# Two-layer trunk: chunked relative-bias attention, then forgetting attention with shared keys

A Trainium2 kernel in Tile, and a series of changes to it. Each change is traced through the code, then its result is given.

Each `unit` multiplies a transposed activation, held as `hi` and `lo` parts in `big` slots, by weight blocks that SP loads and ScalarE and VectorE split, and the two row tiles accumulate in PSUM. Sixteen groups of two heads run in each layer. The attention of a group is a generator, `side_a` or `side_b`, and `drive` advances it by the step tables between the weight blocks of the next units. The generators end by writing two heads of `oA` or `oB`, which the output projections `unit(oA)` and `unit(oB)` read at `k = 2b` and `2b + 1` in block `b`. Semaphores are derived from the order in which the code traces reads and writes, so a write must be traced before the reads that depend on it.

## The reference

~~~python
import jax, jax.numpy as jnp
from jax import lax
import numpy as np
D_MODEL = 2048
BATCH = 1
SEQ = 256
DEPTH = 2
CHUNK = 64
EXPAND = 2
D_INNER = EXPAND * D_MODEL
HEAD_DIM = 128
N_HEADS = D_INNER // HEAD_DIM
N_LEFT_CHUNKS = 8
BAND = (N_LEFT_CHUNKS + 1) * CHUNK
REL_CLIP = 256
N_REL = 2 * REL_CLIP + 1
Q_BLOCK = 128
N_A_LAYERS = DEPTH // 2
N_B_LAYERS = DEPTH - N_A_LAYERS
EPS = 1e-6
NEG_INF = -1e30
kernel_name = "yoco_chunked_relbias_forgetting_attn"
def rms_norm(x, g):
    xf = x.astype(jnp.float32)
    y = xf * lax.rsqrt(jnp.mean(xf * xf, axis=-1, keepdims=True) + EPS)
    return (y * g.astype(jnp.float32)).astype(x.dtype)
def split_heads(t):
    return t.reshape(t.shape[0], t.shape[1], N_HEADS, HEAD_DIM)
def chunked_relbias_attention(q, k, v, rel_bias):
    b, s = q.shape[0], q.shape[1]
    n_chunks = s // CHUNK
    pad = N_LEFT_CHUNKS * CHUNK
    k_pad = jnp.pad(k, ((0, 0), (pad, 0), (0, 0), (0, 0)))
    v_pad = jnp.pad(v, ((0, 0), (pad, 0), (0, 0), (0, 0)))
    qi = jnp.arange(CHUNK)[:, None]
    kj = jnp.arange(BAND)[None, :]
    rel_idx = jnp.clip(pad + qi - kj, -REL_CLIP, REL_CLIP) + REL_CLIP
    bias = rel_bias.astype(jnp.float32)[:, rel_idx]
    scale = HEAD_DIM ** -0.5
    band_pos = jnp.arange(BAND)
    def one_chunk(c):
        start = c * CHUNK
        q_c = lax.dynamic_slice_in_dim(q, start, CHUNK, axis=1)
        k_c = lax.dynamic_slice_in_dim(k_pad, start, BAND, axis=1)
        v_c = lax.dynamic_slice_in_dim(v_pad, start, BAND, axis=1)
        sc = jnp.einsum('bqhd,bkhd->bhqk', q_c, k_c).astype(jnp.float32) * scale + bias
        valid = (start + band_pos) >= pad
        sc = jnp.where(valid[None, None, None, :], sc, NEG_INF)
        p = jax.nn.softmax(sc, axis=-1).astype(v.dtype)
        return jnp.einsum('bhqk,bkhd->bqhd', p, v_c)
    out = lax.map(one_chunk, jnp.arange(n_chunks))
    return jnp.moveaxis(out, 0, 1).reshape(b, s, N_HEADS, HEAD_DIM)
def forgetting_attention(q, k, v, cum_logf_h):
    s = q.shape[1]
    scale = HEAD_DIM ** -0.5
    outs = []
    for i in range(s // Q_BLOCK):
        q0 = i * Q_BLOCK
        end = q0 + Q_BLOCK
        q_b = q[:, q0:end]
        k_b = k[:, :end]
        v_b = v[:, :end]
        sc = jnp.einsum('bqhd,bkhd->bhqk', q_b, k_b).astype(jnp.float32) * scale
        decay = cum_logf_h[:, :, q0:end, None] - cum_logf_h[:, :, None, :end]
        causal = (q0 + jnp.arange(Q_BLOCK))[:, None] >= jnp.arange(end)[None, :]
        sc = jnp.where(causal[None, None], sc + decay, NEG_INF)
        p = jax.nn.softmax(sc, axis=-1).astype(v.dtype)
        outs.append(jnp.einsum('bhqk,bkhd->bqhd', p, v_b))
    return jnp.concatenate(outs, axis=1)
def setup_inputs(seed: int = 0) -> dict:
    key = jax.random.key(seed)
    ks = jax.random.split(key, 16)
    f32 = jnp.float32
    d_scale = D_MODEL ** -0.5
    out_scale = 0.5 * D_INNER ** -0.5
    x = jax.random.normal(ks[0], (BATCH, SEQ, D_MODEL), f32)
    a_norm = 1.0 + 0.02 * jax.random.normal(ks[1], (N_A_LAYERS, D_MODEL), f32)
    a_w_in = d_scale * jax.random.normal(ks[2], (N_A_LAYERS, D_MODEL, 4 * D_INNER), f32)
    a_rel_bias = 0.1 * jax.random.normal(ks[3], (N_A_LAYERS, N_HEADS, N_REL), f32)
    a_w_out = out_scale * jax.random.normal(ks[4], (N_A_LAYERS, D_INNER, D_MODEL), f32)
    kv_norm = 1.0 + 0.02 * jax.random.normal(ks[5], (D_MODEL,), f32)
    kv_w = d_scale * jax.random.normal(ks[6], (D_MODEL, 2 * D_INNER), f32)
    f_w = d_scale * jax.random.normal(ks[7], (D_MODEL, N_HEADS), f32)
    f_b = jnp.linspace(1.0, 5.0, N_HEADS, dtype=f32) + 0.1 * jax.random.normal(ks[8], (N_HEADS,), f32)
    b_norm = 1.0 + 0.02 * jax.random.normal(ks[9], (N_B_LAYERS, D_MODEL), f32)
    b_w_in = d_scale * jax.random.normal(ks[10], (N_B_LAYERS, D_MODEL, 2 * D_INNER), f32)
    b_w_out = out_scale * jax.random.normal(ks[11], (N_B_LAYERS, D_INNER, D_MODEL), f32)
    final_norm = 1.0 + 0.02 * jax.random.normal(ks[12], (D_MODEL,), f32)
    return {"x": x, "a_norm": a_norm, "a_w_in": a_w_in, "a_rel_bias": a_rel_bias,
            "a_w_out": a_w_out, "kv_norm": kv_norm, "kv_w": kv_w, "f_w": f_w,
            "f_b": f_b, "b_norm": b_norm, "b_w_in": b_w_in, "b_w_out": b_w_out,
            "final_norm": final_norm}
def reference(x, a_norm, a_w_in, a_rel_bias, a_w_out, kv_norm, kv_w, f_w, f_b,
              b_norm, b_w_in, b_w_out, final_norm):
    b, s, _ = x.shape
    k_sh = v_sh = cum_logf_h = None
    for layer in range(DEPTH):
        if layer < N_A_LAYERS:
            h = rms_norm(x, a_norm[layer])
            q, k, v, g = jnp.split(h @ a_w_in[layer], 4, axis=-1)
            o = chunked_relbias_attention(split_heads(q), split_heads(k), split_heads(v),
                                          a_rel_bias[layer]).reshape(b, s, D_INNER)
            x = x + (o * jax.nn.silu(g)) @ a_w_out[layer]
        else:
            if layer == N_A_LAYERS:
                h_kv = rms_norm(x, kv_norm)
                k_s, v_s = jnp.split(h_kv @ kv_w, 2, axis=-1)
                k_sh, v_sh = split_heads(k_s), split_heads(v_s)
                logf = jax.nn.log_sigmoid((h_kv @ f_w + f_b).astype(jnp.float32))
                cum_logf_h = jnp.transpose(jnp.cumsum(logf, axis=1), (0, 2, 1))
            lb = layer - N_A_LAYERS
            h = rms_norm(x, b_norm[lb])
            q, g = jnp.split(h @ b_w_in[lb], 2, axis=-1)
            o = forgetting_attention(split_heads(q), k_sh, v_sh, cum_logf_h).reshape(b, s, D_INNER)
            x = x + (o * jax.nn.silu(g)) @ b_w_out[lb]
    return rms_norm(x, final_norm)
_drawn_inputs = setup_inputs
def setup_inputs(seed=0):
    import zlib
    import numpy as np
    out = dict(_drawn_inputs(seed))
    spreads = {}
    factors = {'a_norm': 8.0,
     'a_rel_bias': 8.0,
     'kv_norm': 8.0,
     'f_w': 2.932,
     'b_norm': 8.0,
     'final_norm': 2.903}
    for name, (base, spread) in spreads.items():
        noise = np.random.default_rng([zlib.crc32(name.encode()), seed]).standard_normal(out[name].shape)
        drawn = base * np.exp(spread * noise) if base else spread * noise
        out[name] = __import__('jax').numpy.asarray(drawn.astype(out[name].dtype))
    for name, factor in factors.items():
        out[name] = (out[name] * factor).astype(out[name].dtype)
    return out
~~~

## The kernel

This version passes the check below.

~~~python
import numpy as np
from contextlib import ExitStack
import concourse.bass as bass
import concourse.tile as tile
from concourse import mybir
from concourse.masks import make_identity
from concourse._compat import with_exitstack
F32 = mybir.dt.float32
F32R = mybir.dt.float32r
AF = mybir.ActivationFunctionType
OP = mybir.AluOpType
AX = mybir.AxisListType
P = 128
S = 256
NT = S // P
D = 2048
DI = 4096
H = 32
DH = 128
CHUNK = 64
REL = 256
NREL = 2 * REL + 1
EPS = 1e-6
NEG = -1e30
SCALE = DH ** -0.5
KD = D // P
KI = DI // P
HG = 2
NG = H // HG
GC = HG * DH
UN = 512
KB = 2
SQ = 32
RAW = 5
DEPTH = 2
LATE = 8
KEPT = 5
BIG = 8
TERMS = 8
QK_STEPS = {0: 1, 1: 1, 2: 1, 3: 1, 4: 1, 5: 1, 6: 1, 7: 1}
PV_STEPS = {0: 2, 1: 2, 2: 1, 3: 1, 5: 1, 6: 1, 7: 1}
B1_STEPS = {0: 1, 1: 1, 2: 1, 3: 1, 4: 1, 5: 1, 6: 1, 7: 1}
B2_STEPS = {0: 2, 1: 1, 3: 1, 4: 1, 5: 1, 6: 1}
BO_STEPS = {i: 1 for i in range(16)}
def r32(ap):
    return ap.bitcast(F32)
@with_exitstack
def trunk(ctx, tc, x, a_norm, a_w_in, a_rel, a_w_out, kv_norm, kv_w, f_w, f_b,
          b_norm, b_w_in, b_w_out, final_norm, out):
    nc = tc.nc
    pe, act, dve, pool, sp = nc.tensor, nc.scalar, nc.vector, nc.gpsimd, nc.sync
    const = ctx.enter_context(tc.tile_pool(name="const", bufs=1))
    big = ctx.enter_context(tc.tile_pool(name="big", bufs=16))
    stream = ctx.enter_context(tc.tile_pool(name="stream", bufs=3))
    att = ctx.enter_context(tc.tile_pool(name="att", bufs=1))
    small = ctx.enter_context(tc.tile_pool(name="small", bufs=2))
    ps_acc = ctx.enter_context(tc.tile_pool(name="ps_acc", bufs=4, space=bass.MemoryType.PSUM))
    ps_at = ctx.enter_context(tc.tile_pool(name="ps_at", bufs=4, space=bass.MemoryType.PSUM))
    dram = ctx.enter_context(tc.tile_pool(name="dram", bufs=1, space=bass.MemoryType.DRAM))
    def bank(name):
        return ps_at.tile([P, 512], F32, name=name, tag="at")
    def big_tile(shape, dt, name):
        return big.tile(shape, dt, name=name, tag="big")
    xf = x.rearrange("b (t p) d -> p (b t) d", p=P)
    of = out.rearrange("b (t p) d -> p (b t) d", p=P)
    ident = const.tile([P, P], F32, name="ident")
    make_identity(nc, ident)
    gain = const.tile([P, 3 * KD], F32, name="gain")
    warm = const.tile([P, 1], F32, name="warm")
    pool.memset(warm, 0.0)
    act.activation(warm, warm, AF.Exp)
    def load_gains(norms, k0, eng):
        n = len(norms) * KD
        grow = small.tile([2 * KD, P], F32, name=f"grow{k0}", tag="grow", bufs=1)
        for i, g in enumerate(norms):
            eng.dma_start(out=grow[i * KD:(i + 1) * KD, :], in_=g.rearrange("(k p) -> k p", p=P))
        ps = bank(f"gain_ps{k0}")
        pe.transpose(ps[:, :n], grow[:n], ident[:n, :n])
        dve.tensor_copy(gain[:, k0:k0 + n], ps[:, :n])
    load_gains([a_norm], 0, act)
    GA, GKV, GB = 0, KD, 2 * KD
    triu = const.tile([P, P], F32, name="triu")
    pool.memset(triu, 1.0)
    pool.affine_select(out=triu, in_=triu, compare_op=OP.is_ge, fill=0.0, base=0,
                       pattern=[[1, P]], channel_multiplier=-1)
    ones = const.tile([P, P], F32, name="ones")
    pool.memset(ones, 1.0)
    def rstd_of(ssq, name, n=NT):
        v = small.tile([P, n], F32, name=f"v_{name}", tag="rs_v")
        dve.tensor_scalar(v, ssq, 1.0 / D, EPS, op0=OP.mult, op1=OP.add)
        sd = small.tile([P, n], F32, name=f"sd_{name}", tag="rs_sd")
        act.activation(sd, v, AF.Sqrt)
        y = small.tile([P, n], F32, name=f"y_{name}", tag="rs_y")
        dve.reciprocal(y, sd)
        r = const.tile([P, n], F32, name=f"rstd_{name}")
        e = small.tile([P, n], F32, name=f"e_{name}", tag="rs_e")
        dve.tensor_mul(e, y, y)
        dve.tensor_mul(e, e, v)
        dve.tensor_scalar(e, e, -0.5, 1.5, op0=OP.mult, op1=OP.add)
        dve.tensor_mul(r, y, e)
        if n < NT:
            return r, None
        hr = const.tile([P, n], F32, name=f"half_{name}")
        dve.tensor_scalar(hr, r, 0.5, None, op0=OP.mult)
        return r, hr
    class Stat:
        def __init__(self, name, n):
            self.hi = [big_tile([P, BIG, S], F32R, name=f"{name}h{i}") for i in range(n // BIG)]
            self.lo = [big_tile([P, BIG, S], F32R, name=f"{name}l{i}") for i in range(n // BIG)]
        def h(self, k):
            return self.hi[k // BIG][:, k % BIG, :]
        def l(self, k):
            return self.lo[k // BIG][:, k % BIG, :]
    def split_x(dst, src_ps, k, g0):
        hi, lo = dst.h(k), dst.l(k)
        gk = gain[:, g0 + k:g0 + k + 1]
        act.activation(hi, src_ps, AF.Copy, scale=gk)
        dve.scalar_tensor_tensor(lo, src_ps, gk, r32(hi), op0=OP.mult, op1=OP.subtract)
    def x_to_T(src, k0, outs):
        for c in range(0, 4, 2):
            ps = bank(f"xT_{k0 + c}")
            for i in range(2):
                for t in range(NT):
                    pe.transpose(ps[:, i * S + t * P:i * S + (t + 1) * P],
                                 src[t][:, (c + i) * P:(c + i + 1) * P], ident)
            for i in range(2):
                for dst, g0 in outs:
                    split_x(dst, ps[:, i * S:(i + 1) * S], k0 + c + i, g0)
    def mm3(acc, lhs, k, t, hi, lo, nk):
        ts = slice(t * P, (t + 1) * P)
        pe.matmul(acc[t], lhs.h(k)[:, ts], hi, start=k == 0, stop=False)
        pe.matmul(acc[t], lhs.h(k)[:, ts], lo, start=False, stop=False)
        pe.matmul(acc[t], lhs.l(k)[:, ts], hi, start=False, stop=k == nk - 1)
    class Feed:
        def __init__(self, specs):
            self.todo = ((spec, b) for spec in specs for b in range(spec["nk"] // KB))
            self.ready = []
            self.loads = []
        def load(self):
            for spec, b in self.todo:
                raw = stream.tile([P, KB, UN], F32, name=f"{spec['name']}_raw{b}", tag="raw", bufs=RAW)
                width = UN // len(spec["segs"])
                wr = spec["w"].rearrange("(k p) c -> p k c", p=P)
                for i, c in enumerate(spec["segs"]):
                    sp.dma_start(out=raw[:, :, i * width:(i + 1) * width],
                                 in_=wr[:, b * KB:(b + 1) * KB, c:c + width])
                self.loads.append((spec, b, raw))
                return
        def prepare(self):
            self.load()
            if not self.loads:
                return
            spec, b, raw = self.loads.pop(0)
            nm, h = spec["name"], b - (spec["nk"] // KB - spec["late"])
            if 0 <= h < spec["kept"]:
                both = big_tile([P, 2, KB, UN], F32R, f"{nm}_keep{b}")
                hi, lo = both[:, 0], both[:, 1]
            else:
                hi = stream.tile([P, KB, UN], F32R, name=f"{nm}_hi{b}", tag="hi")
                lo = stream.tile([P, KB, UN], F32R, name=f"{nm}_lo{b}", tag="lo")
            act.activation(hi, raw, AF.Copy)
            self.split = dve.tensor_sub(lo, raw, r32(hi))
            self.ready.append((hi, lo))
        def get(self):
            while len(self.ready) <= DEPTH:
                n = len(self.ready)
                self.prepare()
                if len(self.ready) == n:
                    break
            return self.ready.pop(0)
    def spec(name, w, segs, nk, late=0, kept=0):
        return dict(name=name, w=w, segs=segs, nk=nk, late=late, kept=kept)
    specs = []
    for g in range(NG):
        specs.append(spec(f"aqk{g}", a_w_in, [g * GC, DI + g * GC], KD))
        specs.append(spec(f"avg{g}", a_w_in, [2 * DI + g * GC, 3 * DI + g * GC], KD))
    for u in range(4):
        specs.append(spec(f"ao{u}", a_w_out, [u * UN], KI))
    for g in range(NG):
        specs.append(spec(f"bkv{g}", kv_w, [g * GC, DI + g * GC], KD))
        specs.append(spec(f"bqg{g}", b_w_in, [g * GC, DI + g * GC], KD))
    for u in range(4):
        last = u == 3
        specs.append(spec(f"bo{u}", b_w_out, [u * UN], KI, LATE if last else 0, KEPT if last else 0))
    feed = Feed(specs)
    order = iter(specs)
    def unit(lhs):
        sp_ = next(order)
        nk, nb = sp_["nk"], sp_["nk"] // KB
        acc = [ps_acc.tile([P, UN], F32, name=f"{sp_['name']}_acc{t}", tag="acc") for t in range(NT)]
        held = []
        for b in range(nb):
            hi, lo = feed.get()
            hold = b >= nb - sp_["late"]
            if hold:
                held.append((b, hi, lo))
            for j in range(KB):
                for t in range(1 if hold else NT):
                    mm3(acc, lhs, b * KB + j, t, hi[:, j], lo[:, j], nk)
            yield acc
        for b, hi, lo in held:
            for j in range(KB):
                mm3(acc, lhs, b * KB + j, 1, hi[:, j], lo[:, j], nk)
    def flip(dst, src, i):
        for j in range(P // SQ):
            dve.transpose(dst[j * SQ:(j + 1) * SQ, ..., i * SQ:(i + 1) * SQ],
                          src[i * SQ:(i + 1) * SQ, ..., j * SQ:(j + 1) * SQ])
    def evac_scaled(acc, c0, c1, rs, dst):
        for t in range(NT):
            act.activation(dst[:, t], acc[t][:, c0:c1], AF.Copy, scale=rs[:, t:t + 1])
    def split(src, tag):
        hi = att.tile(list(src.shape), F32R, name=f"{tag}h", tag=f"{tag}h")
        act.activation(hi, src, AF.Copy)
        lo = att.tile(list(src.shape), F32R, name=f"{tag}l", tag=f"{tag}l")
        dve.tensor_sub(lo, src, r32(hi))
        return hi, lo
    def dot3(out_, a, b, stop=True):
        pe.matmul(out_, a[0], b[0], start=True, stop=False)
        pe.matmul(out_, a[0], b[1], start=False, stop=False)
        pe.matmul(out_, a[1], b[0], start=False, stop=stop)
    def attention(g, bias1, bias0, qkT, vg, half, ocat):
        kh, kl = split(qkT[:, HG:], "wide")
        qh, ql = split(qkT[:, :HG, P:], "q1")
        yield
        s1p = bank("s1p")[:, :].rearrange("p (i s) -> p i s", i=HG)
        s0p = bank("s0p")[:, :HG * P].rearrange("p (i s) -> p i s", i=HG)
        for i in range(HG):
            dot3(s1p[:, i], (qh[:, i], ql[:, i]), (kh[:, i], kl[:, i]))
        for i in range(HG):
            pe.matmul(s0p[:, i], qkT[:, i, :P], qkT[:, HG + i, :P], start=True, stop=True)
        s = att.tile([P, HG, 1 + NT, P], F32, name="s", tag="s")
        sv = s.rearrange("p i c k -> p i (c k)")
        nm = small.tile([P, NT, HG], F32, name="nm")
        sm = small.tile([P, NT, HG], F32, name="sm")
        for t, sp_, s_, bias in ((1, s1p, sv[:, :, P:], bias1), (0, s0p, sv[:, :, :P], bias0)):
            dve.scalar_tensor_tensor(s_, sp_, SCALE, bias, op0=OP.mult, op1=OP.add)
            dve.tensor_reduce(nm[:, t], s_, axis=AX.X, op=OP.max, negate=True)
            for i in range(HG):
                act.activation(s_[:, i], s_[:, i], AF.Exp, bias=nm[:, t, i:i + 1],
                               accum_out=sm[:, t, i:i + 1])
            yield
        pT = att.tile([P, HG, 1 + NT, P], F32, name="pT")
        for b in range(P // SQ):
            flip(pT, s, b)
            yield
        ph, pl = split(pT[:, :, :NT].rearrange("p i c q -> p i (c q)"), "wide")
        c = small.tile([P, NT, HG], F32, name="csc")
        dve.reciprocal(c, sm)
        dve.tensor_mul(c, c, half[:, :, None].to_broadcast([P, NT, HG]))
        (vh, vl, v1), gs = vg()
        op = bank("op").rearrange("p (i s) -> p i s", i=HG)
        for i in range(HG):
            cols = slice(i * DH, (i + 1) * DH)
            dot3(op[:, i], (vh[:, cols], vl[:, cols]), (ph[:, i], pl[:, i]), False)
            pe.matmul(op[:, i, P:], v1[:, cols], pT[:, i, NT], start=False, stop=True)
        for t in range(NT):
            for i in range(HG):
                cols = slice(i * DH, (i + 1) * DH)
                act.activation(gs[:, t, cols], gs[:, t, cols], AF.Copy, scale=c[:, t, i:i + 1])
        yield
        gT = att.tile([P, HG, NT, P], F32, name="gT", tag="s")
        gsv, gTv = gs.rearrange("p t (i d) -> p t i d", d=DH), gT.rearrange("p i t q -> p t i q")
        for b in range(P // SQ):
            flip(gTv, gsv, b)
            if b % 2:
                yield
        oT = att.tile([P, HG, S], F32, name="oT", tag="pT")
        dve.tensor_mul(oT, op, gT.rearrange("p i t q -> p i (t q)"))
        h0 = g * HG
        hi = ocat.hi[h0 // BIG][:, h0 % BIG:h0 % BIG + HG, :]
        lo = ocat.lo[h0 // BIG][:, h0 % BIG:h0 % BIG + HG, :]
        act.activation(hi, oT, AF.Copy)
        dve.tensor_sub(lo, oT, r32(hi))
        yield
    def v_split(acc, c0, rs):
        hi = att.tile([P, GC], F32R, name="vh")
        lo = att.tile([P, GC], F32R, name="vl")
        v1 = att.tile([P, GC], F32, name="v1")
        src = acc[0][:, c0:c0 + GC]
        act.activation(hi, src, AF.Copy, scale=rs[:, 0:1])
        dve.scalar_tensor_tensor(lo, src, rs[:, 0:1], r32(hi), op0=OP.mult, op1=OP.subtract)
        act.activation(v1, acc[1][:, c0:c0 + GC], AF.Copy, scale=rs[:, 1:2])
        return hi, lo, v1
    def flip_rows(qkT, rows_, c0, c1):
        dst = qkT[:, c0:c1].rearrange("p c (t q) -> p t c q", t=NT)
        src = rows_.rearrange("p t (c d) -> p t c d", d=DH)[:, :, c0:c1]
        for b in range(P // SQ):
            flip(dst, src, b)
            yield
    def rows(n, name):
        return att.tile([P, NT, n], F32, name=name, tag=name)
    def heads(name):
        return att.tile([P, 2 * HG, S], F32, name=name, tag="qkT")
    def gate_from(acc, c0, half):
        gs = att.tile([P, NT, GC], F32, name="gs")
        for t in range(NT):
            th = gs[:, t]
            act.activation(th, acc[t][:, c0:c0 + GC], AF.Tanh, scale=half[:, t:t + 1])
            dve.scalar_tensor_tensor(gs[:, t], th, 1.0, acc[t][:, c0:c0 + GC], op0=OP.add, op1=OP.mult)
        return gs
    xT = Stat("xT", KD)
    xs = [big_tile([P, D], F32, name=f"x{t}") for t in range(NT)]
    ssq = const.tile([P, NT, 4], F32, name="ssq")
    def load_x(q):
        cs = slice(q * UN, (q + 1) * UN)
        for t in range(NT):
            sp.dma_start(out=xs[t][:, cs], in_=xf[:, t, cs])
        x_to_T([xs[t][:, cs] for t in range(NT)], q * 4, [(xT, GA)])
    def norm_a():
        junk = att.tile([P, UN], F32, name="junk", tag="s")
        for q in range(4):
            cs = slice(q * UN, (q + 1) * UN)
            for t in range(NT):
                dve.scalar_tensor_tensor(junk, xs[t][:, cs], 1.0, xs[t][:, cs],
                                         op0=OP.mult, op1=OP.mult, accum_out=ssq[:, t, q:q + 1])
        tot = const.tile([P, NT], F32, name="tot")
        dve.tensor_reduce(tot, ssq, axis=AX.X, op=OP.add)
        return rstd_of(tot, "a")
    def first():
        for q in range(1, 4):
            load_x(q)
            yield
            yield
    load_x(0)
    ahead = first()
    oA = Stat("oA", KI)
    side = None
    def side_a(g, accs):
        tb = att.tile([P, HG, S], F32, name="tb", tag="tb", bufs=2)
        for lo_, hi_, c0 in ((0, CHUNK, CHUNK), (CHUNK, P, 0)):
            pool.dma_start(out=tb[lo_:hi_, :, c0:], in_=bass.AP(
                tensor=a_rel.tensor, offset=a_rel.offset + g * HG * NREL + REL + 1 - P + lo_ + c0,
                ap=[[1, hi_ - lo_], [NREL, HG], [1, S - c0]]))
        pool.memset(tb[:CHUNK, :, :CHUNK], NEG)
        bias1 = tb[:, :, ::-1]
        bias0 = tb[:, :, P - 1::-1]
        qk = rows(UN, "qk")
        evac_scaled(accs["qk"], 0, UN, rsA, qk)
        yield
        qkT = heads("qkT")
        yield from flip_rows(qkT, qk, 0, 2 * HG)
        def vg():
            return accs["v"], accs["g"]
        yield from attention(g, bias1, bias0, qkT, vg, halfA, oA)
    def close_vg(accs):
        accs["v"] = v_split(accs["vg"], 0, rsA)
        accs["g"] = gate_from(accs["vg"], GC, halfA)
    def advance(side, n=1):
        if side is not None:
            for _ in range(n):
                next(side, None)
    def drive(gen, side, steps):
        acc = None
        for i, acc in enumerate(gen):
            advance(side, steps.get(i, 0))
        return acc
    def finish(side):
        advance(side, 99)
    prev = None
    for g in range(NG):
        accs = {}
        accs["qk"] = drive(unit(xT),
                           prev if g else ahead, PV_STEPS if g else {i: 1 for i in range(8)})
        if g == 0:
            load_gains([kv_norm, b_norm], KD, pool)
            rsA, halfA = norm_a()
        finish(prev)
        prev = side_a(g, accs)
        advance(prev)
        accs["vg"] = drive(unit(xT), prev, QK_STEPS)
        close_vg(accs)
    x1d = dram.tile([P, NT, D], F32, name="x1d")
    ssq1 = const.tile([P, NT, 4], F32, name="ssq1")
    xkv = Stat("xkv", KD)
    xb = Stat("xb", KD)
    def x1_to_T(xin, u):
        xinT = heads("xinT")
        for _ in flip_rows(xinT, xin, 0, 2 * HG):
            yield
        for i in range(4):
            for dst, g0 in ((xkv, GKV), (xb, GB)):
                split_x(dst, xinT[:, i], u * 4 + i, g0)
            yield
    for u in range(4):
        cs = slice(u * UN, (u + 1) * UN)
        xin = rows(UN, "qk")
        for t in range(NT):
            pool.dma_start(out=xin[:, t], in_=xf[:, t, cs])
        acc = drive(unit(oA), prev, BO_STEPS if u else PV_STEPS)
        finish(prev)
        prev = None
        for t in range(NT):
            dve.tensor_add(xin[:, t], acc[t], xin[:, t])
            pool.dma_start(out=x1d[:, t, cs], in_=xin[:, t])
        if u < 3:
            prev = x1_to_T(xin, u)
        else:
            x_to_T([xin[:, t] for t in range(NT)], u * 4, [(xkv, GKV), (xb, GB)])
        for t in range(NT):
            act.activation(att.tile([P, UN], F32, name="junk", tag="s"), xin[:, t], AF.Square, accum_out=ssq1[:, t, u:u + 1])
    tot1 = const.tile([P, NT], F32, name="tot1")
    dve.tensor_reduce(tot1, ssq1, axis=AX.X, op=OP.add)
    rsB, halfB = rstd_of(tot1, "b")
    fw = att.tile([P, KD, H], F32, name="fw", tag="s")
    pool.dma_start(out=fw, in_=f_w.rearrange("(k p) h -> p k h", p=P))
    fwh = att.tile([P, KD, H], F32R, name="fwh", tag="wideh")
    fwl = att.tile([P, KD, H], F32R, name="fwl", tag="widel")
    act.activation(fwh, fw, AF.Copy)
    dve.tensor_sub(fwl, fw, r32(fwh))
    fb = const.tile([P, H], F32, name="fb")
    pool.dma_start(out=fb, in_=bass.AP(tensor=f_b.tensor, offset=f_b.offset, ap=[[0, P], [1, H]]))
    cum = const.tile([P, NT, H], F32, name="cum")
    cumd = dram.tile([H, S], F32, name="cumd")
    def forget():
        zp = bank("zp")[:H, :S]
        for k in range(KD):
            pe.matmul(zp, fwh[:, k], xkv.h(k), start=k == 0, stop=False)
            pe.matmul(zp, fwl[:, k], xkv.h(k), start=False, stop=False)
            pe.matmul(zp, fwh[:, k], xkv.l(k), start=False, stop=k == KD - 1)
        zT = const.tile([H, S], F32, name="cTs")
        act.activation(zT, zp, AF.Copy)
        yield
        ps = bank("fps")
        for t in range(NT):
            pe.transpose(ps[:, t * H:(t + 1) * H], zT[:, t * P:(t + 1) * P], ident[:H, :H])
        n = NT * H
        wt = att.tile([P, 6, n], F32, name="f_work", tag="s")
        w = {nm: wt[:, i] for i, nm in enumerate(("z", "a", "e", "s", "s2", "q"))}
        w["l"] = const.tile([P, n], F32, name="f_l")
        for t in range(NT):
            dve.scalar_tensor_tensor(w["z"][:, t * H:(t + 1) * H], ps[:, t * H:(t + 1) * H],
                                     rsB[:, t:t + 1], fb, op0=OP.mult, op1=OP.add)
        dve.scalar_tensor_tensor(w["a"], w["z"], -1.0, w["z"], op0=OP.mult, op1=OP.max)
        act.activation(w["e"], w["a"], AF.Exp, scale=-1.0)
        dve.tensor_scalar(w["s2"], w["e"], 2.0, None, op0=OP.add)
        dve.reciprocal(w["s"], w["s2"])
        dve.tensor_mul(w["s"], w["s"], w["e"])
        dve.tensor_mul(w["s2"], w["s"], w["s"])
        dve.tensor_scalar(w["q"], w["s2"], 1.0 / (2 * TERMS + 1), None, op0=OP.mult)
        for i in range(TERMS - 1, 0, -1):
            dve.scalar_tensor_tensor(w["q"], w["q"], 1.0 / (2 * i + 1), w["s2"], op0=OP.add, op1=OP.mult)
        dve.scalar_tensor_tensor(w["q"], w["q"], 1.0, w["s"], op0=OP.add, op1=OP.mult)
        dve.tensor_scalar(w["a"], w["z"], 0.0, None, op0=OP.min)
        dve.scalar_tensor_tensor(w["l"], w["q"], -2.0, w["a"], op0=OP.mult, op1=OP.add)
        yield
        cp = bank("cp")
        for t in range(NT):
            for c in range(t + 1):
                pe.matmul(cp[:, t * H:(t + 1) * H], triu if c == t else ones, w["l"][:, c * H:(c + 1) * H],
                          start=c == 0, stop=c == t)
        dve.tensor_copy(cum, cp[:, :n].rearrange("p (t h) -> p t h", t=NT))
        yield
        cT = bank("cT")
        for t in range(NT):
            pe.transpose(cT[:H, t * P:(t + 1) * P], cum[:, t], ident)
        dve.tensor_copy(zT, cT[:H, :S])
        pool.dma_start(out=cumd, in_=zT)
        yield
    oB = Stat("oB", KI)
    def side_b(g, accs):
        cb = att.tile([P, HG, S], F32, name="cb", tag="tb", bufs=2)
        pool.dma_start(out=cb, in_=bass.AP(tensor=cumd.tensor, offset=cumd.offset + g * HG * S,
                                           ap=[[0, P], [S, HG], [1, S]]))
        d0 = att.tile([P, HG, P], F32, name="d0")
        for i in range(HG):
            h = g * HG + i
            act.activation(d0[:, i], cb[:, i, :P], AF.Identity, bias=cum[:, 0, h:h + 1], scale=-1.0)
            act.activation(cb[:, i], cb[:, i], AF.Identity, bias=cum[:, 1, h:h + 1], scale=-1.0)
        for ap in (cb[:, :, P:], d0):
            pool.affine_select(out=ap, in_=ap, compare_op=OP.is_ge, fill=NEG, base=0,
                               pattern=[[0, HG], [-1, P]], channel_multiplier=1)
        qk = rows(UN, "qk")
        evac_scaled(accs["kv"], 0, GC, rsB, qk[:, :, GC:])
        v = v_split(accs["kv"], GC, rsB)
        yield
        qkT = heads("qkT")
        yield from flip_rows(qkT, qk, HG, 2 * HG)
        evac_scaled(accs["qg"], 0, GC, rsB, qk[:, :, :GC])
        gs = gate_from(accs["qg"], GC, halfB)
        yield
        yield from flip_rows(qkT, qk, 0, HG)
        yield from attention(g, cb, d0, qkT, lambda: (v, gs), halfB, oB)
    prev = None
    fg = forget()
    for g in range(NG):
        accs = {}
        accs["kv"] = drive(unit(xkv), prev, B1_STEPS)
        accs["qg"] = drive(unit(xb),
                           prev if g else fg, B2_STEPS if g else {1: 1, 2: 1, 4: 1, 6: 1})
        finish(prev)
        prev = side_b(g, accs)
        advance(prev, 6)
    gfin = big_tile([P, D], F32, name="gfin")
    pool.dma_start(out=gfin, in_=bass.AP(tensor=final_norm.tensor, offset=final_norm.offset, ap=[[0, P], [1, D]]))
    ssq2 = const.tile([P, NT, 4], F32, name="ssq2")
    xg = [big_tile([P, D], F32, name=f"xg{t}") for t in range(NT)]
    def residual(acc, xin, u, t):
        cs = slice(u * UN, (u + 1) * UN)
        dve.tensor_add(xin[:, t], acc[t], xin[:, t])
        act.activation(att.tile([P, UN], F32, name="junk", tag="s"), xin[:, t], AF.Square,
                       accum_out=ssq2[:, t, u:u + 1])
        dve.tensor_mul(xg[t][:, cs], xin[:, t], gfin[:, cs])
    def finish_tile(t):
        tot = const.tile([P, 1], F32, name=f"tot2_{t}")
        dve.tensor_reduce(tot, ssq2[:, t], axis=AX.X, op=OP.add)
        rs, _ = rstd_of(tot, f"f{t}", 1)
        for u in range(4):
            cs = slice(u * UN, (u + 1) * UN)
            if u % 2:
                act.activation(xg[t][:, cs], xg[t][:, cs], AF.Copy, scale=rs)
            else:
                dve.tensor_scalar(xg[t][:, cs], xg[t][:, cs], rs, None, op0=OP.mult)
            sp.dma_start(out=of[:, t, cs], in_=xg[t][:, cs])
    for u in range(4):
        xin = rows(UN, "qk")
        pool.dma_start(out=xin, in_=x1d[:, :, u * UN:(u + 1) * UN])
        last = u == 3
        acc = drive(unit(oB), prev, BO_STEPS)
        finish(prev)
        prev = None
        for t in range(NT):
            residual(acc, xin, u, t)
            if last:
                finish_tile(t)
_INS = ["x", "a_norm", "a_w_in", "a_rel_bias", "a_w_out", "kv_norm", "kv_w", "f_w", "f_b",
        "b_norm", "b_w_in", "b_w_out", "final_norm"]
_LAYER = {"a_norm", "a_w_in", "a_rel_bias", "a_w_out", "b_norm", "b_w_in", "b_w_out"}
def kernel(**inputs):
    import concourse.bacc as bacc
    from concourse.bass_utils import run_bass_kernel_spmd
    nc = bacc.Bacc("TRN2", target_bir_lowering=False, num_devices=1)
    arrays, args = {}, []
    for name in _INS:
        a = np.ascontiguousarray(inputs[name])
        if name in _LAYER:
            a = a.reshape(a.shape[1:])
        arrays[f"in_{name}"] = a
        args.append(nc.dram_tensor(f"in_{name}", a.shape, mybir.dt.from_np(a.dtype), kind="ExternalInput").ap())
    o = nc.dram_tensor("out_0", (1, S, D), F32, kind="ExternalOutput").ap()
    with tile.TileContext(nc) as tc:
        trunk(tc, *args, o)
    r = run_bass_kernel_spmd(nc, [arrays], core_ids=[0])
    return r.results[0]["out_0"]
~~~

## The check

Each version is built for the chip and then run in the instruction-level simulator with its race detector on. The run must end, and the outputs must be finite and agree with the reference within bounds. A version can fail by a data race (a PSUM bank conflict among them), a semaphore race, a deadlock, NaN or inf, wrong values, a read of memory that it has not written, or a refusal by the build. The simulator fills memory that was never written with NaN and refuses most reads of bytes that still belong to an earlier tile. Tile gives a tile its slot at its first write; tiles of one tag take their slots in the order in which the code first writes them, while other ready work may be reordered; a deadlock over slots is found when the kernel is built.

## Change 1, to the kernel above

~~~diff
--- before.py
+++ after.py
@@ -38,10 +38,10 @@
 BIG = 8
 TERMS = 8
 QK_STEPS = {0: 1, 1: 1, 2: 1, 3: 1, 4: 1, 5: 1, 6: 1, 7: 1}
-PV_STEPS = {0: 2, 1: 2, 2: 1, 3: 1, 5: 1, 6: 1, 7: 1}
-B1_STEPS = {0: 1, 1: 1, 2: 1, 3: 1, 4: 1, 5: 1, 6: 1, 7: 1}
+PV_STEPS = {0: 2, 1: 2, 2: 1, 3: 1, 4: 1, 5: 1, 6: 1, 7: 1}
+B1_STEPS = {0: 2, 1: 1, 2: 1, 3: 1, 4: 1, 5: 1, 6: 1, 7: 1}
 B2_STEPS = {0: 2, 1: 1, 3: 1, 4: 1, 5: 1, 6: 1}
-BO_STEPS = {i: 1 for i in range(16)}
+BO_STEPS = {i: 2 if i < 4 else 1 for i in range(16)}
 def r32(ap):
     return ap.bitcast(F32)
 @with_exitstack
@@ -76,8 +76,8 @@
             eng.dma_start(out=grow[i * KD:(i + 1) * KD, :], in_=g.rearrange("(k p) -> k p", p=P))
         ps = bank(f"gain_ps{k0}")
         pe.transpose(ps[:, :n], grow[:n], ident[:n, :n])
-        dve.tensor_copy(gain[:, k0:k0 + n], ps[:, :n])
-    load_gains([a_norm], 0, act)
+        return dve.tensor_copy(gain[:, k0:k0 + n], ps[:, :n])
+    gain_a = load_gains([a_norm], 0, act)
     GA, GKV, GB = 0, KD, 2 * KD
     triu = const.tile([P, P], F32, name="triu")
     pool.memset(triu, 1.0)
@@ -136,6 +136,7 @@
             self.todo = ((spec, b) for spec in specs for b in range(spec["nk"] // KB))
             self.ready = []
             self.loads = []
+            self.splits = []
         def load(self):
             for spec, b in self.todo:
                 raw = stream.tile([P, KB, UN], F32, name=f"{spec['name']}_raw{b}", tag="raw", bufs=RAW)
@@ -159,14 +160,16 @@
                 hi = stream.tile([P, KB, UN], F32R, name=f"{nm}_hi{b}", tag="hi")
                 lo = stream.tile([P, KB, UN], F32R, name=f"{nm}_lo{b}", tag="lo")
             act.activation(hi, raw, AF.Copy)
-            self.split = dve.tensor_sub(lo, raw, r32(hi))
+            self.splits.append(dve.tensor_sub(lo, raw, r32(hi)))
             self.ready.append((hi, lo))
-        def get(self):
+        def fill(self):
             while len(self.ready) <= DEPTH:
                 n = len(self.ready)
                 self.prepare()
                 if len(self.ready) == n:
                     break
+        def get(self):
+            self.fill()
             return self.ready.pop(0)
     def spec(name, w, segs, nk, late=0, kept=0):
         return dict(name=name, w=w, segs=segs, nk=nk, late=late, kept=kept)
@@ -247,6 +250,7 @@
         c = small.tile([P, NT, HG], F32, name="csc")
         dve.reciprocal(c, sm)
         dve.tensor_mul(c, c, half[:, :, None].to_broadcast([P, NT, HG]))
+        yield
         (vh, vl, v1), gs = vg()
         op = bank("op").rearrange("p (i s) -> p i s", i=HG)
         for i in range(HG):
@@ -321,7 +325,9 @@
             load_x(q)
             yield
             yield
-    load_x(0)
+    with tc.issue_after(gain_a.ins):
+        load_x(0)
+        feed.fill()
     ahead = first()
     oA = Stat("oA", KI)
     side = None
@@ -363,7 +369,8 @@
                            prev if g else ahead, PV_STEPS if g else {i: 1 for i in range(8)})
         if g == 0:
             load_gains([kv_norm, b_norm], KD, pool)
-            rsA, halfA = norm_a()
+            with tc.issue_after(feed.splits[4].ins):
+                rsA, halfA = norm_a()
         finish(prev)
         prev = side_a(g, accs)
         advance(prev)
~~~

The change adds a yield to `attention`, raises several step counts, splits `fill` out of `Feed.get`, and places early work inside `tc.issue_after` blocks. Two things are to be checked: whether the edge from `norm_a` to `feed.splits[4]` closes no cycle of waits, and whether the last `side_b` writes its `oB` slices before the first `unit(oB)` traces the matmuls that read them.

By the end of the first `drive(unit(xT), ...)`, eight calls of `get` have left ten entries in `feed.splits`. So `feed.splits[4]` is the `lo` subtraction of weight block 4, traced before `norm_a`. It needs the fifth of five `raw` slots, its own `hi`, and the `lo` slot that block 1's matmuls give up; those read `xT` at `k` 2 and 3, made by `load_x(0)`. None of this uses `junk`, `ssq`, `rsA` or `halfA`, so the edge runs one way and closes no cycle. The edges to `gain_a` run back too: that copy is traced before `load_x(0)` and `feed.fill()` and needs `grow`, `ident` and one transpose, none of which waits for them.

`side_b` has ten yields of its own: 1, 4, 1 and 4. `attention` now has twelve, so step 22 writes heads 30 and 31 of `oB`. `advance(prev, 6)` gives 6, `BO_STEPS` adds two after each of blocks 0 to 3, making 14, and one after each of blocks 4 to 11, making 22.

Only block 15 reads those heads, so its matmuls are traced after the write and wait for it. `side_a` needs 17 steps; 9 precede `unit(oA)`, and `PV_STEPS` adds the other 8 by block 5.

Verdict: it passes the check.

Result: the version passed the check.

## Change 2, on top of change 1

~~~diff
--- before.py
+++ after.py
@@ -39,9 +39,9 @@
 TERMS = 8
 QK_STEPS = {0: 1, 1: 1, 2: 1, 3: 1, 4: 1, 5: 1, 6: 1, 7: 1}
 PV_STEPS = {0: 2, 1: 2, 2: 1, 3: 1, 4: 1, 5: 1, 6: 1, 7: 1}
-B1_STEPS = {0: 2, 1: 1, 2: 1, 3: 1, 4: 1, 5: 1, 6: 1, 7: 1}
+B1_STEPS = {0: 1, 1: 1, 2: 1, 3: 1, 4: 1, 5: 1, 6: 1, 7: 1}
 B2_STEPS = {0: 2, 1: 1, 3: 1, 4: 1, 5: 1, 6: 1}
-BO_STEPS = {i: 2 if i < 4 else 1 for i in range(16)}
+BO_STEPS = {i: 1 for i in range(16)}
 def r32(ap):
     return ap.bitcast(F32)
 @with_exitstack
~~~

The change sets `B1_STEPS` and `BO_STEPS` to one step per block and leaves `attention` and the other step tables alone. Two things are to be checked: whether the last `side_b` writes its `oB` slices before block 15 of the first `unit(oB)` reads them, and whether `finish(prev)` runs every leftover step before the next `side_b` reuses the `att` tiles.

In `side_b`, ten yields precede `attention`: one after `v_split`, four for the key flips, one after `gate_from`, four for the query flips. `attention` has twelve: 1, 2, 4, 1, 1, 2 and 1. Step 22 therefore writes `hi` and `lo` of heads 30 and 31. The last group gets 6 steps from `advance(prev, 6)` and then one after each block of `unit(oB)`. After block 14 the total is 6 + 15 = 21. Block 15 is traced next, and its first operand `lhs.h(k)` with `k` 30 lies in `oB.hi[3]`, in a slice that nothing has written.

In the group loop the tables give 6 + 8 + 7 = 21, and `finish(prev)` runs step 22 before `prev = side_b(g, accs)`, so reuse of the `att` tiles is in order. After the last group, though, `finish(prev)` stands behind `drive(unit(oB), prev, BO_STEPS)`.

`xkv` and `xb` hold eight of sixteen `big` slots, so `oB` lies in the eight that `oA` left. Block 15 reads bytes that still belong to `oA`, and the real write comes later.

Verdict: it reads memory that it has not written, or goes out of bounds.

Result: the version read memory that it had not written, or went out of bounds.

~~~text
RuntimeError: Attempt to read data for sbuf tensor oBh3_8485 (id: 1361) accessed memory that's potentially conflicting with
  - oAh3_148 (line 63, id: 31)
~~~

## Change 3, on top of change 1

~~~diff
--- before.py
+++ after.py
@@ -38,10 +38,10 @@
 BIG = 8
 TERMS = 8
 QK_STEPS = {0: 1, 1: 1, 2: 1, 3: 1, 4: 1, 5: 1, 6: 1, 7: 1}
-PV_STEPS = {0: 2, 1: 2, 2: 1, 3: 1, 4: 1, 5: 1, 6: 1, 7: 1}
-B1_STEPS = {0: 2, 1: 1, 2: 1, 3: 1, 4: 1, 5: 1, 6: 1, 7: 1}
+PV_STEPS = {0: 2, 1: 2, 2: 1, 3: 1, 5: 1, 6: 1, 7: 1}
+B1_STEPS = {0: 1, 1: 1, 2: 1, 3: 1, 4: 1, 5: 1, 6: 1, 7: 1}
 B2_STEPS = {0: 2, 1: 1, 3: 1, 4: 1, 5: 1, 6: 1}
-BO_STEPS = {i: 2 if i < 4 else 1 for i in range(16)}
+BO_STEPS = {i: 1 for i in range(16)}
 def r32(ap):
     return ap.bitcast(F32)
 @with_exitstack
@@ -66,9 +66,6 @@
     ident = const.tile([P, P], F32, name="ident")
     make_identity(nc, ident)
     gain = const.tile([P, 3 * KD], F32, name="gain")
-    warm = const.tile([P, 1], F32, name="warm")
-    pool.memset(warm, 0.0)
-    act.activation(warm, warm, AF.Exp)
     def load_gains(norms, k0, eng):
         n = len(norms) * KD
         grow = small.tile([2 * KD, P], F32, name=f"grow{k0}", tag="grow", bufs=1)
@@ -111,10 +108,11 @@
             return self.hi[k // BIG][:, k % BIG, :]
         def l(self, k):
             return self.lo[k // BIG][:, k % BIG, :]
+    made = []
     def split_x(dst, src_ps, k, g0):
         hi, lo = dst.h(k), dst.l(k)
         gk = gain[:, g0 + k:g0 + k + 1]
-        act.activation(hi, src_ps, AF.Copy, scale=gk)
+        made.append(act.activation(hi, src_ps, AF.Copy, scale=gk))
         dve.scalar_tensor_tensor(lo, src_ps, gk, r32(hi), op0=OP.mult, op1=OP.subtract)
     def x_to_T(src, k0, outs):
         for c in range(0, 4, 2):
@@ -250,13 +248,7 @@
         c = small.tile([P, NT, HG], F32, name="csc")
         dve.reciprocal(c, sm)
         dve.tensor_mul(c, c, half[:, :, None].to_broadcast([P, NT, HG]))
-        yield
         (vh, vl, v1), gs = vg()
-        op = bank("op").rearrange("p (i s) -> p i s", i=HG)
-        for i in range(HG):
-            cols = slice(i * DH, (i + 1) * DH)
-            dot3(op[:, i], (vh[:, cols], vl[:, cols]), (ph[:, i], pl[:, i]), False)
-            pe.matmul(op[:, i, P:], v1[:, cols], pT[:, i, NT], start=False, stop=True)
         for t in range(NT):
             for i in range(HG):
                 cols = slice(i * DH, (i + 1) * DH)
@@ -268,6 +260,12 @@
             flip(gTv, gsv, b)
             if b % 2:
                 yield
+        op = bank("op").rearrange("p (i s) -> p i s", i=HG)
+        for i in range(HG):
+            cols = slice(i * DH, (i + 1) * DH)
+            dot3(op[:, i], (vh[:, cols], vl[:, cols]), (ph[:, i], pl[:, i]), False)
+            pe.matmul(op[:, i, P:], v1[:, cols], pT[:, i, NT], start=False, stop=True)
+        yield
         oT = att.tile([P, HG, S], F32, name="oT", tag="pT")
         dve.tensor_mul(oT, op, gT.rearrange("p i t q -> p i (t q)"))
         h0 = g * HG
@@ -326,7 +324,9 @@
             yield
             yield
     with tc.issue_after(gain_a.ins):
+        feed.prepare()
         load_x(0)
+    with tc.issue_after(gain_a.ins), tc.issue_after(made[-1].ins):
         feed.fill()
     ahead = first()
     oA = Stat("oA", KI)
~~~

The change lowers three step tables, removes `warm`, moves the `op` matmuls behind the `gT` flips with a yield after them, and orders the first `feed.fill` behind `made[-1]`. Two things are to be checked: whether the `issue_after` edges on `gain_a` and `made[-1]` leave no cycle, and whether the last group's `oB` slices are written before `unit(oB)` reads them.

`feed.prepare()` traces weight block 0, and `load_x(0)` appends four entries to `made`, so `made[-1]` is the ScalarE copy for `k` 3. `feed.fill()` then traces blocks 1 and 2, with their ScalarE work behind `made[-1]` and their VectorE work behind `gain_a`. `gain_a` needs `grow`, `ident` and one transpose; `made[-1]` needs `xs`, transposes and `gain`. Neither needs a weight block, so every edge points back to work that can finish, and there is no cycle.

In `attention` the yield after `c` is gone and one follows the `op` matmuls. The count is 1 + 2 + 4 + 1 + 2 + 1 + 1 = 12, and with the ten yields of `side_b` the heads 30 and 31 are written in step 22. The last group has 6 steps before `unit(oB)`, and `BO_STEPS` now adds one per block, so 21 are done after block 14.

Block 15 is traced next and reads `oB.hi[3]` at `k` 30. That slice lies in a `big` slot which `oA` left, and step 22 follows only after block 15. The matmul reads `oA`'s old bytes.

Verdict: it reads memory that it has not written, or goes out of bounds.

Result: the version read memory that it had not written, or went out of bounds.

~~~text
RuntimeError: Attempt to read data for sbuf tensor oBh3_8482 (id: 1360) accessed memory that's potentially conflicting with
  - oAh3_145 (line 63, id: 30)
~~~

## Change 4, on top of change 1

~~~diff
--- before.py
+++ after.py
@@ -38,7 +38,7 @@
 BIG = 8
 TERMS = 8
 QK_STEPS = {0: 1, 1: 1, 2: 1, 3: 1, 4: 1, 5: 1, 6: 1, 7: 1}
-PV_STEPS = {0: 2, 1: 2, 2: 1, 3: 1, 4: 1, 5: 1, 6: 1, 7: 1}
+PV_STEPS = {0: 2, 1: 1, 2: 1, 3: 1, 4: 1, 5: 1, 6: 1}
 B1_STEPS = {0: 2, 1: 1, 2: 1, 3: 1, 4: 1, 5: 1, 6: 1, 7: 1}
 B2_STEPS = {0: 2, 1: 1, 3: 1, 4: 1, 5: 1, 6: 1}
 BO_STEPS = {i: 2 if i < 4 else 1 for i in range(16)}
@@ -111,10 +111,11 @@
             return self.hi[k // BIG][:, k % BIG, :]
         def l(self, k):
             return self.lo[k // BIG][:, k % BIG, :]
+    made = []
     def split_x(dst, src_ps, k, g0):
         hi, lo = dst.h(k), dst.l(k)
         gk = gain[:, g0 + k:g0 + k + 1]
-        act.activation(hi, src_ps, AF.Copy, scale=gk)
+        made.append(act.activation(hi, src_ps, AF.Copy, scale=gk))
         dve.scalar_tensor_tensor(lo, src_ps, gk, r32(hi), op0=OP.mult, op1=OP.subtract)
     def x_to_T(src, k0, outs):
         for c in range(0, 4, 2):
@@ -250,13 +251,7 @@
         c = small.tile([P, NT, HG], F32, name="csc")
         dve.reciprocal(c, sm)
         dve.tensor_mul(c, c, half[:, :, None].to_broadcast([P, NT, HG]))
-        yield
         (vh, vl, v1), gs = vg()
-        op = bank("op").rearrange("p (i s) -> p i s", i=HG)
-        for i in range(HG):
-            cols = slice(i * DH, (i + 1) * DH)
-            dot3(op[:, i], (vh[:, cols], vl[:, cols]), (ph[:, i], pl[:, i]), False)
-            pe.matmul(op[:, i, P:], v1[:, cols], pT[:, i, NT], start=False, stop=True)
         for t in range(NT):
             for i in range(HG):
                 cols = slice(i * DH, (i + 1) * DH)
@@ -268,6 +263,12 @@
             flip(gTv, gsv, b)
             if b % 2:
                 yield
+        op = bank("op").rearrange("p (i s) -> p i s", i=HG)
+        for i in range(HG):
+            cols = slice(i * DH, (i + 1) * DH)
+            dot3(op[:, i], (vh[:, cols], vl[:, cols]), (ph[:, i], pl[:, i]), False)
+            pe.matmul(op[:, i, P:], v1[:, cols], pT[:, i, NT], start=False, stop=True)
+        yield
         oT = att.tile([P, HG, S], F32, name="oT", tag="pT")
         dve.tensor_mul(oT, op, gT.rearrange("p i t q -> p i (t q)"))
         h0 = g * HG
@@ -326,7 +327,9 @@
             yield
             yield
     with tc.issue_after(gain_a.ins):
+        feed.prepare()
         load_x(0)
+    with tc.issue_after(gain_a.ins), tc.issue_after(made[-1].ins):
         feed.fill()
     ahead = first()
     oA = Stat("oA", KI)
~~~

The change shortens `PV_STEPS`, moves the `op` matmuls behind the `gT` flips with a yield after them, and orders the first `feed.fill` behind `made[-1]`. Two things are to be checked: whether the last group's `oA` and `oB` slices are written before `unit(oA)` and `unit(oB)` read them, and whether the `issue_after` edges on `gain_a` and `made[-1]` leave no cycle.

`attention` loses the yield after `c` and gains one after the `op` matmuls, so it keeps 1 + 2 + 4 + 1 + 2 + 1 + 1 = 12. `side_a` writes its heads in step 1 + 4 + 12 = 17. Nine steps precede `unit(oA)`, and `PV_STEPS` adds 2 after block 0 and 1 after each of blocks 1 to 6, which makes 17 after block 6. `side_b` needs 22: 6 from `advance(prev, 6)`, 8 after blocks 0 to 3, 8 after blocks 4 to 11. Heads 30 and 31 are read only in block 15 of either unit, so both writes are traced first. The moved `op` matmuls still read `pT` ahead of `oT`, which shares its tag, and `vg()` is called in step 13, after `close_vg` at step 9.

`made[-1]` is the ScalarE copy for `k` 3 from `load_x(0)`, and it needs `xs`, transposes and `gain`. `gain_a` needs `grow`, `ident` and a transpose. `feed.fill()` puts blocks 1 and 2 behind both. Neither waits for a weight block, so no cycle forms.

Verdict: it passes the check.

Result: the version passed the check.

## Change 5, to the kernel above

~~~diff
--- before.py
+++ after.py
@@ -32,9 +32,6 @@
 KB = 2
 SQ = 32
 RAW = 5
-DEPTH = 2
-LATE = 8
-KEPT = 5
 BIG = 8
 TERMS = 8
 QK_STEPS = {0: 1, 1: 1, 2: 1, 3: 1, 4: 1, 5: 1, 6: 1, 7: 1}
@@ -66,9 +63,6 @@
     ident = const.tile([P, P], F32, name="ident")
     make_identity(nc, ident)
     gain = const.tile([P, 3 * KD], F32, name="gain")
-    warm = const.tile([P, 1], F32, name="warm")
-    pool.memset(warm, 0.0)
-    act.activation(warm, warm, AF.Exp)
     def load_gains(norms, k0, eng):
         n = len(norms) * KD
         grow = small.tile([2 * KD, P], F32, name=f"grow{k0}", tag="grow", bufs=1)
@@ -131,67 +125,26 @@
         pe.matmul(acc[t], lhs.h(k)[:, ts], hi, start=k == 0, stop=False)
         pe.matmul(acc[t], lhs.h(k)[:, ts], lo, start=False, stop=False)
         pe.matmul(acc[t], lhs.l(k)[:, ts], hi, start=False, stop=k == nk - 1)
-    class Feed:
-        def __init__(self, specs):
-            self.todo = ((spec, b) for spec in specs for b in range(spec["nk"] // KB))
-            self.ready = []
-            self.loads = []
-        def load(self):
-            for spec, b in self.todo:
-                raw = stream.tile([P, KB, UN], F32, name=f"{spec['name']}_raw{b}", tag="raw", bufs=RAW)
-                width = UN // len(spec["segs"])
-                wr = spec["w"].rearrange("(k p) c -> p k c", p=P)
-                for i, c in enumerate(spec["segs"]):
-                    sp.dma_start(out=raw[:, :, i * width:(i + 1) * width],
-                                 in_=wr[:, b * KB:(b + 1) * KB, c:c + width])
-                self.loads.append((spec, b, raw))
-                return
-        def prepare(self):
-            self.load()
-            if not self.loads:
-                return
-            spec, b, raw = self.loads.pop(0)
-            nm, h = spec["name"], b - (spec["nk"] // KB - spec["late"])
-            if 0 <= h < spec["kept"]:
-                both = big_tile([P, 2, KB, UN], F32R, f"{nm}_keep{b}")
+    def unit(name, lhs, nk, w, segs, late=0, kept=0):
+        acc = [ps_acc.tile([P, UN], F32, name=f"{name}_acc{t}", tag="acc") for t in range(NT)]
+        wr = w.rearrange("(k p) c -> p k c", p=P)
+        width = UN // len(segs)
+        nb = nk // KB
+        held = []
+        for b in range(nb):
+            raw = stream.tile([P, KB, UN], F32, name=f"{name}_raw{b}", tag="raw", bufs=RAW)
+            for i, c in enumerate(segs):
+                sp.dma_start(out=raw[:, :, i * width:(i + 1) * width],
+                             in_=wr[:, b * KB:(b + 1) * KB, c:c + width])
+            hold = b >= nb - late
+            if hold and b < nb - late + kept:
+                both = big_tile([P, 2, KB, UN], F32R, f"{name}_keep{b}")
                 hi, lo = both[:, 0], both[:, 1]
             else:
-                hi = stream.tile([P, KB, UN], F32R, name=f"{nm}_hi{b}", tag="hi")
-                lo = stream.tile([P, KB, UN], F32R, name=f"{nm}_lo{b}", tag="lo")
+                hi = stream.tile([P, KB, UN], F32R, name=f"{name}_hi{b}", tag="hi")
+                lo = stream.tile([P, KB, UN], F32R, name=f"{name}_lo{b}", tag="lo")
             act.activation(hi, raw, AF.Copy)
-            self.split = dve.tensor_sub(lo, raw, r32(hi))
-            self.ready.append((hi, lo))
-        def get(self):
-            while len(self.ready) <= DEPTH:
-                n = len(self.ready)
-                self.prepare()
-                if len(self.ready) == n:
-                    break
-            return self.ready.pop(0)
-    def spec(name, w, segs, nk, late=0, kept=0):
-        return dict(name=name, w=w, segs=segs, nk=nk, late=late, kept=kept)
-    specs = []
-    for g in range(NG):
-        specs.append(spec(f"aqk{g}", a_w_in, [g * GC, DI + g * GC], KD))
-        specs.append(spec(f"avg{g}", a_w_in, [2 * DI + g * GC, 3 * DI + g * GC], KD))
-    for u in range(4):
-        specs.append(spec(f"ao{u}", a_w_out, [u * UN], KI))
-    for g in range(NG):
-        specs.append(spec(f"bkv{g}", kv_w, [g * GC, DI + g * GC], KD))
-        specs.append(spec(f"bqg{g}", b_w_in, [g * GC, DI + g * GC], KD))
-    for u in range(4):
-        last = u == 3
-        specs.append(spec(f"bo{u}", b_w_out, [u * UN], KI, LATE if last else 0, KEPT if last else 0))
-    feed = Feed(specs)
-    order = iter(specs)
-    def unit(lhs):
-        sp_ = next(order)
-        nk, nb = sp_["nk"], sp_["nk"] // KB
-        acc = [ps_acc.tile([P, UN], F32, name=f"{sp_['name']}_acc{t}", tag="acc") for t in range(NT)]
-        held = []
-        for b in range(nb):
-            hi, lo = feed.get()
-            hold = b >= nb - sp_["late"]
+            dve.tensor_sub(lo, raw, r32(hi))
             if hold:
                 held.append((b, hi, lo))
             for j in range(KB):
@@ -359,7 +312,7 @@
     prev = None
     for g in range(NG):
         accs = {}
-        accs["qk"] = drive(unit(xT),
+        accs["qk"] = drive(unit(f"aqk{g}", xT, KD, a_w_in, [g * GC, DI + g * GC]),
                            prev if g else ahead, PV_STEPS if g else {i: 1 for i in range(8)})
         if g == 0:
             load_gains([kv_norm, b_norm], KD, pool)
@@ -367,7 +320,7 @@
         finish(prev)
         prev = side_a(g, accs)
         advance(prev)
-        accs["vg"] = drive(unit(xT), prev, QK_STEPS)
+        accs["vg"] = drive(unit(f"avg{g}", xT, KD, a_w_in, [2 * DI + g * GC, 3 * DI + g * GC]), prev, QK_STEPS)
         close_vg(accs)
     x1d = dram.tile([P, NT, D], F32, name="x1d")
     ssq1 = const.tile([P, NT, 4], F32, name="ssq1")
@@ -386,7 +339,7 @@
         xin = rows(UN, "qk")
         for t in range(NT):
             pool.dma_start(out=xin[:, t], in_=xf[:, t, cs])
-        acc = drive(unit(oA), prev, BO_STEPS if u else PV_STEPS)
+        acc = drive(unit(f"ao{u}", oA, KI, a_w_out, [u * UN]), prev, BO_STEPS if u else PV_STEPS)
         finish(prev)
         prev = None
         for t in range(NT):
@@ -484,8 +437,8 @@
     fg = forget()
     for g in range(NG):
         accs = {}
-        accs["kv"] = drive(unit(xkv), prev, B1_STEPS)
-        accs["qg"] = drive(unit(xb),
+        accs["kv"] = drive(unit(f"bkv{g}", xkv, KD, kv_w, [g * GC, DI + g * GC]), prev, B1_STEPS)
+        accs["qg"] = drive(unit(f"bqg{g}", xb, KD, b_w_in, [g * GC, DI + g * GC]),
                            prev if g else fg, B2_STEPS if g else {1: 1, 2: 1, 4: 1, 6: 1})
         finish(prev)
         prev = side_b(g, accs)
@@ -515,7 +468,7 @@
         xin = rows(UN, "qk")
         pool.dma_start(out=xin, in_=x1d[:, :, u * UN:(u + 1) * UN])
         last = u == 3
-        acc = drive(unit(oB), prev, BO_STEPS)
+        acc = drive(unit(f"bo{u}", oB, KI, b_w_out, [u * UN], 8 if last else 0, 5), prev, BO_STEPS)
         finish(prev)
         prev = None
         for t in range(NT):
~~~

The change removes `Feed`, the spec list and `warm`, and makes `unit` load and split each weight block just before its matmuls. Two things are to be checked: whether every `unit` call passes the weight, columns and `nk` that belong to its `lhs`, and whether the blocks in `held` fit the `big`, `hi` and `lo` slots until their second-tile matmuls have run.

The `aqk` and `avg` calls give `xT`, `KD` and `a_w_in` with offsets 0, `DI`, `2 * DI` and `3 * DI`, which are the q, k, v and g quarters. `ao` pairs `oA` with `a_w_out` and `KI`, `bkv` pairs `xkv` with `kv_w`, `bqg` pairs `xb` with `b_w_in`, and `bo` pairs `oB` with `b_w_out` and `KI`. Weight rows are 2048 for `KD` and 4096 for `KI`, so every call matches its `lhs`.

With `late` 0 no `b` reaches `nb`, so `held` stays empty even where `kept` is 5. In `bo3`, blocks 8 to 12 take five `big` slots, and blocks 13 to 15 take all three `hi` and `lo` slots; no later block asks for one. `oB` 8, `gfin` 1, `xg` 2 and these 5 fill exactly 16 `big` slots, and `xkv` and `xb` have had their last readers.

`side_b` has 10 + 11 = 21 steps. Six come from `advance(prev, 6)` and 15 after blocks 0 to 14, so heads 30 and 31 are written ahead of block 15, which reads them.

Verdict: it passes the check.

Result: the version passed the check.

## Change 6, on top of change 5

~~~diff
--- before.py
+++ after.py
@@ -201,11 +201,6 @@
         dve.reciprocal(c, sm)
         dve.tensor_mul(c, c, half[:, :, None].to_broadcast([P, NT, HG]))
         (vh, vl, v1), gs = vg()
-        op = bank("op").rearrange("p (i s) -> p i s", i=HG)
-        for i in range(HG):
-            cols = slice(i * DH, (i + 1) * DH)
-            dot3(op[:, i], (vh[:, cols], vl[:, cols]), (ph[:, i], pl[:, i]), False)
-            pe.matmul(op[:, i, P:], v1[:, cols], pT[:, i, NT], start=False, stop=True)
         for t in range(NT):
             for i in range(HG):
                 cols = slice(i * DH, (i + 1) * DH)
@@ -217,6 +212,12 @@
             flip(gTv, gsv, b)
             if b % 2:
                 yield
+        op = bank("op").rearrange("p (i s) -> p i s", i=HG)
+        for i in range(HG):
+            cols = slice(i * DH, (i + 1) * DH)
+            dot3(op[:, i], (vh[:, cols], vl[:, cols]), (ph[:, i], pl[:, i]), False)
+            pe.matmul(op[:, i, P:], v1[:, cols], pT[:, i, NT], start=False, stop=True)
+        yield
         oT = att.tile([P, HG, S], F32, name="oT", tag="pT")
         dve.tensor_mul(oT, op, gT.rearrange("p i t q -> p i (t q)"))
         h0 = g * HG
@@ -354,10 +355,10 @@
     tot1 = const.tile([P, NT], F32, name="tot1")
     dve.tensor_reduce(tot1, ssq1, axis=AX.X, op=OP.add)
     rsB, halfB = rstd_of(tot1, "b")
-    fw = att.tile([P, KD, H], F32, name="fw", tag="s")
+    fw = stream.tile([P, KD, H], F32, name="fw", tag="raw", bufs=RAW)
     pool.dma_start(out=fw, in_=f_w.rearrange("(k p) h -> p k h", p=P))
-    fwh = att.tile([P, KD, H], F32R, name="fwh", tag="wideh")
-    fwl = att.tile([P, KD, H], F32R, name="fwl", tag="widel")
+    fwh = stream.tile([P, KD, H], F32R, name="fwh", tag="hi")
+    fwl = stream.tile([P, KD, H], F32R, name="fwl", tag="lo")
     act.activation(fwh, fw, AF.Copy)
     dve.tensor_sub(fwl, fw, r32(fwh))
     fb = const.tile([P, H], F32, name="fb")
~~~

The change moves the `op` matmuls behind the `gT` flips with a yield after them, and places `fw`, `fwh` and `fwl` in the `stream` pool. Two things are to be checked: whether `unit(xkv)` can proceed while `fwh` and `fwl` hold `hi` and `lo` slots until `forget` reads them, and whether the last `side_b` writes its `oB` slices before `unit(oB)` reads them.

`fw` fills 2 KiB of a 4 KiB `raw` slot and gives it up after `dve.tensor_sub(fwl, fw, r32(fwh))`. `fwh` and `fwl` keep one of three `hi` and one of three `lo` slots until the `zp` matmuls, traced in `forget`'s first step after block 1 of the first `unit(xb)`. Those need only `fwh`, `fwl`, `xkv` and a bank. Meanwhile the blocks of `unit(xkv)` and the first two of `unit(xb)` share the other two slots, each given up by matmuls on `xkv` or `xb`, whose writes are already traced. That place holds.

`attention` in the version it starts from had eleven yields; the one after the moved `op` matmuls makes twelve: 1 + 2 + 4 + 1 + 2 + 1 + 1. With `side_b`'s own ten, heads 30 and 31 of `oB` are written in step 22. The last group has 6 steps before `unit(oB)`, and `BO_STEPS` adds one per block, so after block 14 the total is 21.

Block 15 is traced next and reads `oB.hi[3]` at `k` 30, in a `big` slot left by `oA`. Step 22 follows block 15, so the matmul takes bytes still belonging to `oA`.

Verdict: it reads memory that it has not written, or goes out of bounds.

Result: the version read memory that it had not written, or went out of bounds.

~~~text
RuntimeError: Attempt to read data for sbuf tensor oBh3_8468 (id: 1354) accessed memory that's potentially conflicting with
  - oAh3_124 (line 60, id: 21)
~~~
